# A change to a kernel

A Trainium2 kernel in Tile for eight cores. Each change is traced through the code before it is run; then its result is given, and at the end why.

## The inputs

From the reference program:

~~~python
D_MODEL = 1024
BATCH = 1
SEQ = 512
DEPTH = 2
N_MIXERS = 2
N_RET = (DEPTH + 1) // 2
N_LRU = DEPTH // 2
RET_HEADS = D_MODEL // 256
RET_DK = 256
RET_DV = 2 * RET_DK
RET_QK_W = RET_HEADS * RET_DK
RET_V_W = RET_HEADS * RET_DV
RET_CHUNK = 128
ROPE_BASE = 10000.0
LRU_WIDTH = 1536
LRU_BLOCK = 256
LRU_BLOCKS = LRU_WIDTH // LRU_BLOCK
LRU_CONV = 4
LRU_C = 8.0
D_FF = ((8 * D_MODEL // 3 + 255) // 256) * 256
NORM_EPS = 1e-6
kernel_name = "hybrid_retention_rglru_sandwich"
_drawn_inputs = setup_float32
def setup_float32(seed: int = 0) -> dict:
    key = jax.random.key(0)
    ks = jax.random.split(key, 16)
    f32 = jnp.float32
    def normal(k, shape, fan_in):
        return jax.random.normal(k, shape, f32) * (fan_in ** -0.5)
    x = jax.random.normal(ks[0], (BATCH, SEQ, D_MODEL), f32)
    ret_w_in = normal(ks[1], (N_RET, D_MODEL, 2 * RET_QK_W + 2 * RET_V_W), D_MODEL)
    ret_w_out = normal(ks[2], (N_RET, RET_V_W, D_MODEL), RET_V_W)
    lru_w_in = normal(ks[3], (N_LRU, D_MODEL, 2 * LRU_WIDTH), D_MODEL)
    lru_conv_w = normal(ks[4], (N_LRU, LRU_CONV, LRU_WIDTH), LRU_CONV)
    lru_conv_b = 0.01 * jax.random.normal(ks[5], (N_LRU, LRU_WIDTH), f32)
    lru_gate_w = normal(ks[6], (N_LRU, 2, LRU_BLOCKS, LRU_BLOCK, LRU_BLOCK), LRU_BLOCK)
    lru_gate_b = 0.01 * jax.random.normal(ks[7], (N_LRU, 2, LRU_BLOCKS, LRU_BLOCK), f32)
    a0 = jax.random.uniform(ks[8], (N_LRU, LRU_WIDTH), f32, minval=0.9, maxval=0.999)
    lru_a_param = jnp.log(a0) - jnp.log1p(-a0)
    lru_w_out = normal(ks[9], (N_LRU, LRU_WIDTH, D_MODEL), LRU_WIDTH)
    norm_g = 1.0 + 0.02 * jax.random.normal(ks[10], (DEPTH, 4, D_MODEL), f32)
    ffn_w_in = normal(ks[11], (DEPTH, D_MODEL, 2 * D_FF), D_MODEL)
    ffn_w_out = normal(ks[12], (DEPTH, D_FF, D_MODEL), D_FF)
    return {"x": x, "ret_w_in": ret_w_in, "ret_w_out": ret_w_out,
            "lru_w_in": lru_w_in, "lru_conv_w": lru_conv_w, "lru_conv_b": lru_conv_b,
            "lru_gate_w": lru_gate_w, "lru_gate_b": lru_gate_b, "lru_a_param": lru_a_param,
            "lru_w_out": lru_w_out, "norm_g": norm_g,
            "ffn_w_in": ffn_w_in, "ffn_w_out": ffn_w_out}
def setup_float32(seed=0):
    import zlib
    import numpy as np
    out = dict(_drawn_inputs(seed))
    spreads = {}
    factors = {'lru_gate_b': 22.854}
    for name, (base, spread) in spreads.items():
        noise = np.random.default_rng([zlib.crc32(name.encode()), seed]).standard_normal(out[name].shape)
        drawn = base * np.exp(spread * noise) if base else spread * noise
        out[name] = __import__('jax').numpy.asarray(drawn.astype(out[name].dtype))
    for name, factor in factors.items():
        out[name] = (out[name] * factor).astype(out[name].dtype)
    return out
def setup_inputs():
    return {k: jnp.asarray(v).astype(jnp.bfloat16) for k, v in setup_float32(0).items()}
~~~

## The kernel

This version passes the check below. Parts that the changes do not touch are left out, as marked.

~~~python
import math
import numpy as np
import ml_dtypes
import concourse.bass as bass
from concourse import mybir
from concourse.libnrt import PhysicalAddress, get_dma_mask_from_physical, logical_to_physical_core_id
BF = mybir.dt.bfloat16
F32 = mybir.dt.float32
ACT = mybir.ActivationFunctionType
ALU = mybir.AluOpType
EPS = 1e-6
D = 1024
T4 = ("core_b", "hbm")
def input_shard_spec():
    return {
        "ret_w_out": (None, T4, None),
        "ffn_w_out": (None, T4, None),
    }
def phys_of(arm, r):
    base = arm.logical - arm.logical % 8
    return logical_to_physical_core_id(base + r, node_id_4=arm.pa.node_id, trn_type="TRN2")
def p2p(tc, cc, plan):
    for arm in tc.SwitchCoreId([mybir.EngineType.Pool]):
        me = arm.logical % 8
        src = arm.pa.phys
        items = plan(me)
        legal = []
        for (r, dst, s, ne, sem) in items:
            pd = phys_of(arm, r)
            legal.append((pd, get_dma_mask_from_physical(src, pd) if pd != src else 0xFFFF))
        taken, masks = 0, [0] * len(items)
        for i in sorted(range(len(items)), key=lambda i: bin(legal[i][1]).count("1")):
            free = [e for e in range(16) if (legal[i][1] & ~taken) >> e & 1][: items[i][3]]
            assert len(free) == items[i][3]
            masks[i] = sum(1 << e for e in free)
            taken |= masks[i]
        ts = []
        for i, (r, dst, s, ne, sem) in enumerate(items):
            pa = PhysicalAddress.from_phys(legal[i][0])
            ts.append(bass.RemoteDMATransfer(
                dma_engine_mask=masks[i], src=s,
                dst=bass.Dst(dst, rid=pa.rid, pnc=pa.pnc, write_sem=sem.sem)))
        if ts:
            cc.remote_dma_fused(ts)
def host_tables():
    bf = ml_dtypes.bfloat16
    L = np.zeros((128, 4, 128), np.float32)
# ... lines 48 to 97 left out
MAGIC = float(0x5F3759DF)
I32 = mybir.dt.int32
MANUAL = (mybir.EngineType.PE, mybir.EngineType.Activation, mybir.EngineType.DVE,
          mybir.EngineType.Pool, mybir.EngineType.SP)
def kernel(tc, ins, outs):
# ... lines 103 to 109 left out
    f_a = pid_a % 4
    p_a = pid_a // 4
    ds = bass.ds
    V, S, G = nc.vector, nc.scalar, nc.gpsimd
    last = {}
    def mm(*a, **k):
        i = nc.tensor.matmul(*a, **k)
        last["pe"] = i
        return i
    def dma(gate=False, **k):
        i = nc.sync.dma_start(**k)
        if gate and "pe" in last:
            tc.add_manual_dep(i.ins, last["pe"].ins.name,
                              mybir.DependencyInfo(mybir.DependencyClass.Sync, mybir.DependencyReason.DATA), reason="pace")
        return i
    def bc(ap, n, pos):
        sh = list(ap.shape)
        sh.insert(pos, n)
        return ap.unsqueeze(pos).to_broadcast(sh)
    with tc.sbuf_pool(name="wp", bufs=1) as wp, tc.sbuf_pool(name="sp", bufs=1) as sp, \
            tc.sbuf_pool(name="tmp", bufs=2) as tp, \
            tc.psum_pool(name="pa", bufs=4) as pa_, tc.psum_pool(name="po", bufs=2) as po_, \
            tc.psum_pool(name="pm", bufs=2) as pm_, tc.manual_schedule(engines=set(MANUAL)):
        def big(shape=(128, 512), dt=F32):
            return pa_.tile(list(shape), dt, name="pbig", tag="pbig")
        def misc(shape, dt=F32):
            return pm_.tile(shape, dt, name="pmisc", tag="pmisc")
        fin = [sp.tile([128, 8, 256], BF, name=f"fin{c}") for c in range(2)]
        xs = [fin[0][:, 4 * c:4 * c + 4, :].rearrange("p a b -> p (a b)") for c in range(2)]
        x2 = ins["x"][0]
        tabA = sp.tile([128, 189], BF, name="tabA")
        grows = sp.tile([64, 128], BF, name="grows")
        xr = sp.tile([64, D], BF, name="xr")
        prow = sp.tile([96, 128], BF, name="prow")
        tabC = sp.tile([128, 642], F32, name="tabC")
        tabB = sp.tile([128, 1280], BF, name="tabB")
        dma(out=xs[0], in_=x2[ds(p * 128, 128), :])
        sdma = S.dma_start
        sdma(out=tabA[:], in_=tab["A"][ds(pid_a, 1), :, :])
        sdma(out=xs[1], in_=x2[ds((3 - p_a) * 128, 128), :])
        sdma(out=grows[:], in_=ins["norm_g"].rearrange("l j (k c) -> (l j k) c", c=128))
        rw = ins["ret_w_in"][0].rearrange("(k p) c -> p k c", p=128)
        wret = wp.tile([128, 8 * 1536], BF, name="wret", tag="W1")
        rofs = [0]
        def load_w(ncols, off):
            t = wret[:, 8 * rofs[0]:8 * (rofs[0] + ncols)].rearrange("p (k c) -> p k c", k=8)
            rofs[0] += ncols
            for i in range(0, 8, 4):
                dma(out=t[:, i:i + 4, :], in_=rw[:, i:i + 4, ds(off, ncols)])
            return t
        wk = load_w(256, 1024 + f * 256)
        dma(out=tabC[:], in_=tab["C"][ds(pid, 1), :, :])
        wv = load_w(512, 2048 + f * 512)
        wq = load_w(256, f * 256)
        dma(out=tabB[:], in_=tab["B"][ds(pid, 1), :, :])
        wg = load_w(512, 4096 + f * 512)
        for c in range(2):
            sdma(out=xr[32 * c:32 * c + 32, :], in_=x2[ds((p_a if c == 0 else 3 - p_a) * 128 + f_a * 32, 32), :])
        sdma(out=prow[0:48, :], in_=ins["lru_conv_w"][0].rearrange("j (k c) -> (j k) c", c=128))
        sdma(out=prow[48:60, :], in_=ins["lru_conv_b"].rearrange("j (k c) -> (j k) c", c=128))
        sdma(out=prow[60:84, :], in_=ins["lru_gate_b"][0].rearrange("g n (k c) -> (g n k) c", c=128))
        sdma(out=prow[84:96, :], in_=ins["lru_a_param"].rearrange("j (k c) -> (j k) c", c=128))
        wro = wp.tile([128, 4, D], BF, name="wro", tag="wro")
        ro = ins["ret_w_out"][0].rearrange("(k p) c -> p k c", p=128)
        for k in range(0, 4, 2):
            dma(out=wro[:, k:k + 2, :], in_=ro[:, k:k + 2, :])
        wf = [None, None]
        def ffn_in_pieces(l):
            wi = wp.tile([128, 8, 1408], BF, name=f"wfi{l}")
            wt = wp.tile([128, 8, 128], BF, name=f"wft{l}", tag="wft")
            wf[l] = [wi, None, wt]
            src = ins["ffn_w_in"][l].rearrange("(k p) c -> p k c", p=128)
            for k in range(0, 8, 2):
                for o, so in ((0, f * 704), (704, f * 704 + 2816)):
                    yield dma(gate=True, out=wi[:, k:k + 2, o:o + 704], in_=src[:, k:k + 2, ds(so, 704)])
            G.tensor_copy(wt[:, :, 0:64], wi[:, :, 640:704])
            G.tensor_copy(wt[:, :, 64:128], wi[:, :, 1344:1408])
        def ffn_out_pieces(l):
            woA = wp.tile([128, 4, D], BF, name=f"wfoA{l}", tag="wro")
            woB = wp.tile([128, 2, D], BF, name=f"wfoB{l}", tag="wfoB")
            wf[l][1] = lambda k: woA[:, k, :] if k < 4 else woB[:, k - 4, :]
            so = ins["ffn_w_out"][l]
            for k in range(0, 4, 2):
                yield dma(gate=True, out=woA[:, k:k + 2, :], in_=so[128 * k:128 * k + 256, :].rearrange("(k p) c -> p k c", p=128))
            yield dma(gate=True, out=woB[:, 0, :], in_=so[512:640, :])
            yield dma(gate=True, out=woB[0:64, 1, :], in_=so[640:704, :])
# ... lines 196 to 200 left out
        def lru_pieces():
            wlru = wp.tile([128, 12 * 1024], BF, name="wlru", tag="W1")
            wu = wlru[:, 0:4096].rearrange("p (k c) -> p k c", k=8)
            wy = wlru[:, 4096:7168].rearrange("p (k c) -> p k c", k=8)
            wlo = wlru[:, 7168:10240].rearrange("p (k c) -> p k c", k=3)
            wgF = wlru[:, 10240:11264].rearrange("p (g k c) -> p g k c", g=2, k=2)
            wgH = wlru[:, 11264:11776].rearrange("p (g k c) -> p g k c", g=2, k=2)
            lru.update(wu=wu, wy=wy, wlo=wlo, wgF=wgF, wgH=wgH)
            lw = ins["lru_w_in"][0].rearrange("(k p) c -> p k c", p=128)
            gw = ins["lru_gate_w"][0]
            lo = ins["lru_w_out"][0]
            for k in range(0, 8, 4):
                dma(gate=True, out=wu[:, k:k + 4, 0:256], in_=lw[:, k:k + 4, ds(cF + 1536, 256)])
                yield
                dma(gate=True, out=wu[:, k:k + 4, 256:384], in_=lw[:, k:k + 4, ds(cHo + 1536, 128)])
                dma(gate=True, out=wu[:, k:k + 4, 384:512], in_=lw[:, k:k + 4, ds(cHx + 1536, 128)])
                yield
            for k in range(0, 8, 4):
                dma(gate=True, out=wy[:, k:k + 4, 0:256], in_=lw[:, k:k + 4, ds(cF, 256)])
                dma(gate=True, out=wy[:, k:k + 4, 256:384], in_=lw[:, k:k + 4, ds(cHo, 128)])
                yield
            for g in range(2):
                dma(gate=True, out=wgF[:, g, :, :], in_=gw[g, ds(Fb, 1), :, :].rearrange("o (k p) c -> p (o k) c", p=128))
                dma(gate=True, out=wgH[:, g, 0, :], in_=gw[g, ds(Hb, 1), ds(fo * 128, 128), ds(fo * 128, 128)].rearrange("o p c -> p (o c)"))
                dma(gate=True, out=wgH[:, g, 1, :], in_=gw[g, ds(Hb, 1), ds(128 - fo * 128, 128), ds(fo * 128, 128)].rearrange("o p c -> p (o c)"))
                yield
            dma(gate=True, out=wlo[:, 0:2, :], in_=lo[ds(cF, 256), :].rearrange("(k p) c -> p k c", p=128))
            yield
            dma(gate=True, out=wlo[:, 2, :], in_=lo[ds(cHo, 128), :])
            yield
        gpost = sp.tile([128, 256], BF, name="gpost")
        def gpost_pieces():
            for q in range(4):
                dma(gate=True, out=gpost[32 * q:32 * q + 32, :],
                    in_=ins["norm_g"][1, 3:4, 256 * q:256 * q + 256].broadcast_to([32, 256]))
            yield
        def chain(*gens):
            for g in gens:
                yield from g
        def pump(gen, n=1):
            for _ in range(n):
                next(gen, None)
        kT_o = sp.tile([128, 2, 256], BF, name="kT_o")
        v_o = sp.tile([128, 2, 512], BF, name="v_o")
        rsb = [[sp.tile([128, D], BF, name=f"rs{b}{c}") for c in range(2)] for b in range(2)]
        hTa = [[sp.tile([128, 4, 8, 32], BF, name=f"hTa{b}{c}") for c in range(2)] for b in range(2)]
        halo = [sp.tile([128, 8, 3], BF, name=f"halo{c}") for c in range(2)]
        cin = [sp.tile([128, 3], F32, name=f"cin{c}") for c in range(2)]
        dummy = [sp.tile([128, 6], BF, name=f"dummy{c}") for c in range(2)]
        onesD = sp.tile([128, 128], BF, name="onesD")
        onesF = sp.tile([128, 128], F32, name="onesF")
        G.memset(onesD[:], 1.0 / D)
        G.memset(onesF[:], 1.0)
        c16 = sp.tile([128, 1], F32, name="c16")
        G.memset(c16[:], 1.0 / 16.0)
        shared = dummy + [kT_o, v_o] + [t for r in rsb for t in r] + [t for r in hTa for t in r] + halo + cin + fin
        ident = tabA[:, 0:128]
        S4 = tabA[:, 128:160]
# ... lines 259 to 261 left out
        Bq = tabC[:, 514:642]
        Lm = tabB[:, 768:1280].rearrange("p (q c) -> p q c", q=4)
        def rsqrt(src, n, name):
            v = tp.tile([128, n], F32, name=f"nv{n}", bufs=3)
            y = tp.tile([128, n], F32, name=f"ny{n}", bufs=3)
            t = tp.tile([128, n], F32, name=f"nt{n}", bufs=2)
            V.tensor_scalar(v[:], src, EPS, None, ALU.add)
            V.tensor_scalar(y[:].bitcast(I32), v[:].bitcast(I32), -0.5, MAGIC, ALU.mult, ALU.add)
            for _ in range(2):
                V.tensor_tensor(t[:], y[:], y[:], ALU.mult)
                V.scalar_tensor_tensor(t[:], t[:], -0.5, v[:], ALU.mult, ALU.mult)
                V.scalar_tensor_tensor(y[:], t[:], 1.5, y[:], ALU.add, ALU.mult)
            return y
        with tc.collective(replica_groups=[list(range(8))], shared_outs=[t[:] for t in shared], sems=22) as cc:
            sems = list(cc.sems)
            new_sem = lambda: sems.pop(0)
            hT0 = fin[1]
            gT = sp.tile([128, 64], F32, name="gT")
            rst = [None, None]
            ss = [tp.tile([128, 1], F32, name="ss") for c in range(2)]
            def xtr(c):
                pt = big((128, 8, 128), BF)
                for k in range(8):
                    nc.tensor.transpose(pt[:, k, :], xs[c][:, 128 * k:128 * k + 128], ident)
                if c == 0:
                    pg = misc([128, 64], BF)
                    nc.tensor.transpose(pg[:], grows[:], tabA[0:64, 0:64])
                    V.tensor_copy(gT[:], pg[:])
                V.tensor_tensor(hT0[:, 0:5, 128 * c:128 * c + 128], pt[:, 0:5, :], bc(gT[:, 0:5], 128, 2), ALU.mult)
                for k in range(5, 8):
                    S.activation(hT0[:, k, 128 * c:128 * c + 128], pt[:, k, :], ACT.Identity, scale=gT[:, k:k + 1])
            def xstat(c):
                junk = tp.tile([128, D], BF, name="junk", tag="part")
                S.activation(junk[:], xs[c], ACT.Square, scale=1.0 / 32.0, accum_out=ss[c][:])
            def xrstd(c):
                rst[c] = rsqrt(ss[c][:], 1, "x")
            xstat(0)
            xtr(0)
            xtr(1)
            xstat(1)
            def proj_fm(w):
                ps = big((128, 2, 256))
                for m in range(2):
                    for k in range(8):
                        mm(ps[:, m, :], w[:, k, 128 * m:128 * m + 128], hT0[:, k, :], start=(k == 0), stop=(k == 7))
                return ps
            def rope(ps, name):
                t1 = tp.tile([128, 2, 256], F32, name="rt1", tag="th")
                t2 = tp.tile([128, 2, 256], F32, name="rt2", tag="th")
                V.tensor_tensor(t1[:], ps[:], bc(cosr[:], 2, 1), ALU.mult)
                V.tensor_tensor(t2[:], ps[:], bc(sinr[:], 2, 1), ALU.mult)
                o = sp.tile([128, 2, 256], BF, name=name, tag="xn1" + ("0" if name == "kT" else "1"))
                V.tensor_tensor(o[:, 0, :], t1[:, 0, :], t2[:, 1, :], ALU.subtract)
                V.tensor_tensor(o[:, 1, :], t2[:, 0, :], t1[:, 1, :], ALU.add)
                return o
# ... lines 317 to 320 left out
            for c in range(2):
                dg = tp.tile([128, 128], F32, name="dg", tag="hs")
                V.tensor_scalar(dg[:], ident, rst[c][:], None, ALU.mult)
                mm(pr[:, 128 * c:128 * c + 128], onesF[:], dg[:], start=True, stop=True)
            cosr = sp.tile([128, 256], F32, name="cosr", tag="xn00")
            sinr = sp.tile([128, 256], F32, name="sinr", tag="xn01")
# ... lines 327 to 331 left out
            def proj_tm(w, c):
                ps = big()
                for k in range(8):
                    mm(ps[:], hT0[:, k, 128 * c:128 * c + 128], w[:, k, :], start=(k == 0), stop=(k == 7))
                return ps
            v = sp.tile([128, 2, 512], BF, name="v", tag="h1")
            for c in range(2):
                ps = proj_tm(wv, c)
                S.activation(v[:, c, :], ps[:], ACT.Identity, scale=rst[c][:])
            s2 = new_sem()
            p2p(tc, cc, lambda me: [((me + 4) % 8, v_o[:], v[:], 8, s2)])
            pq = proj_fm(wq)
            qT = rope(pq, "qT")
            px = big((128, 8, 64), BF)
            for k in range(8):
                nc.tensor.transpose(px[:, k, :], xr[:, 128 * k:128 * k + 128], tabA[0:64, 0:64])
            xT = sp.tile([128, 8, 64], BF, name="xT")
            S.copy(xT[:], px[:])
            xres = [xT[:, :, 0:32], xT[:, :, 32:64]]
            pv = misc([128, 29])
            mm(pv[:], prow[:], sel, start=True, stop=True)
            prm = sp.tile([128, 29], F32, name="prm")
            S.copy(prm[:], pv[:])
            tapcol = lambda j, i: prm[:, 2 * j + i:2 * j + i + 1] if i < 2 else prm[:, 8 + 4 * (i - 2) + j:9 + 4 * (i - 2) + j]
            ab = sp.tile([128, 3], F32, name="ab")
            S.activation(ab[:], prm[:, 26:29], ACT.Abs)
            S.activation(ab[:], ab[:], ACT.Exp, scale=-1.0)
            S.activation(ab[:], ab[:], ACT.Ln, bias=1.0)
            sg = sp.tile([128, 2, 512], BF, name="sg")
            def gproj(c):
                ps = proj_tm(wg, c)
                S.activation(sg[:, c, :], ps[:], ACT.Silu, scale=rst[c][:])
            gproj(0)
            cc.wait_inc(s, 8, acquire=[kT_o[:]], expected_ns=2500)
            P1 = sp.tile([128, 2, 256], BF, name="P1")
            P2 = sp.tile([128, 2, 128], BF, name="P2")
            srcs = [(kT, 0), (kT_o, 0), (kT, 1), (kT_o, 1)]
            for i in (0, 1, 2, 3):
                kt, c = srcs[i]
                n = 256 if i < 2 else 128
                ps = big((128, n))
                for m in range(2):
                    mm(ps[:], kt[:, m, 128 * c:128 * c + 128], qT[:, m, 256 - n:256], start=(m == 0), stop=(m == 1))
                dst = P1[:, i, :] if i < 2 else P2[:, i - 2, :]
                off = 256 * i if i < 2 else 512 + 128 * (i - 2)
                V.tensor_tensor(dst, ps[:], tabB[:, off:off + n], ALU.mult)
            cc.wait_inc(s2, 8, acquire=[v_o[:]], expected_ns=2500)
            def av(c):
                po = big()
                terms = [(P1[:, 0, 128 * c:128 * c + 128], v[:, 0, :])]
                if c == 1:
                    terms.append((P2[:, 0, :], v[:, 1, :]))
                terms.append((P1[:, 1, 128 * c:128 * c + 128], v_o[:, 0, :]))
                if c == 1:
                    terms.append((P2[:, 1, :], v_o[:, 1, :]))
                for i, (l, r) in enumerate(terms):
                    mm(po[:], l, r, start=(i == 0), stop=(i == len(terms) - 1))
                st = tp.tile([128, 6], F32, name="bst")
                V.bn_stats(st[:], po[:])
                mv = tp.tile([128, 2], F32, name="bmv")
                V.bn_aggr(mv[:], st[:])
                rr = rsqrt(mv[:, 1:2], 1, "ln")
                on = tp.tile([128, 512], BF, name="on", tag="pn")
                V.tensor_scalar(on[:], po[:], mv[:, 0:1], rr[:], ALU.subtract, ALU.mult)
                og = tp.tile([128, 512], BF, name="og", tag="ub")
                V.tensor_tensor(og[:], on[:], sg[:, c, :], ALU.mult)
                return og
            def out_proj(lhs, w, nk, dst, klast=128):
                pt = tp.tile([128, D], BF, name="part")
                for h in range(2):
                    ps = po_.tile([128, 512], F32, name="pout", tag="pout")
# ... lines 403 to 417 left out
            def finish_attn(c, og):
                pt = misc([128, 4, 128], BF)
                for i in range(4):
                    nc.tensor.transpose(pt[:, i, :], og[:, 128 * i:128 * i + 128], ident)
                ogT = tp.tile([128, 4, 128], BF, name="ogT", tag="xg")
                S.copy(ogT[:, 0:2, :], pt[:, 0:2, :])
                V.tensor_copy(ogT[:, 2:4, :], pt[:, 2:4, :])
                yield from out_proj(lambda k: ogT[:, k, :], lambda k: wro[:, k, :], 4, rsb[0][c])
            def post(b, c, g1, g2, dst, with_halo=False):
                rs = rsb[b % 2][c]
                cc.wait_inc(rs_sem.pop(0), 16, acquire=[rs[:]], expected_ns=2200)
                ps = misc([128, 320])
                pmv = ps[:, 0:256].rearrange("p (k t) -> p k t", k=8)
                for k in range(8):
                    mm(pmv[:, k, :], rs[:, 128 * k:128 * k + 128], S4, start=True, stop=True)
                sq = tp.tile([128, 8, 32], BF, name="sq")
                S.activation(sq[:], pmv, ACT.Square)
                mg = tp.tile([128, 8, 32], F32, name="mg")
                V.tensor_tensor(mg[:], pmv, bc(gT[:, g1:g1 + 8], 32, 2), ALU.mult)
                yield
                for k in range(8):
                    mm(ps[:, 256:288], onesD[:], sq[:, k, :], start=(k == 0), stop=(k == 7))
                r = rsqrt(ps[:, 256:288], 32, "p")
                V.tensor_tensor(mg[:], mg[:], bc(r[:], 8, 1), ALU.mult)
                xn = sp.tile([128, 8, 32], F32, name=f"xn{b}{c}", tag=f"xn{b}{c}")
                V.tensor_tensor(xn[:], mg[:], xres[c], ALU.add)
                xres[c] = xn[:]
                sq2 = tp.tile([128, 8, 32], BF, name="sq2")
                S.activation(sq2[:], xn[:], ACT.Square)
                xg = tp.tile([128, 8, 32], F32, name="xg")
                V.tensor_tensor(xg[:], xn[:], bc(gT[:, g2:g2 + 8], 32, 2), ALU.mult)
                yield
                for k in range(8):
                    mm(ps[:, 288:320], onesD[:], sq2[:, k, :], start=(k == 0), stop=(k == 7))
                r2 = rsqrt(ps[:, 288:320], 32, "p")
                hs = tp.tile([128, 8, 32], BF, name="hs")
                V.tensor_tensor(hs[:], xg[:], bc(r2[:], 8, 1), ALU.mult)
                s = new_sem()
                if with_halo:
                    hh = tp.tile([128, 8, 3], BF, name="hh")
                    V.tensor_copy(hh[:], hs[:, :, 29:32])
                    sh = new_sem()
                    def plan(me):
                        o = [((me // 4) * 4 + j, dst[:, me % 4], hs[:], 2, s) for j in range(4)]
                        if me % 4 == 3:
                            o += [((1 - me // 4) * 4 + j, halo[c][:], hh[:], 2, sh) for j in range(4)]
                        return o
                    p2p(tc, cc, plan)
                    ag_wait[c] = [(s, 8, dst), (sh, 2, halo[c])]
                else:
                    p2p(tc, cc, lambda me: [((me // 4) * 4 + j, dst[:, me % 4], hs[:], 4, s) for j in range(4)])
                    ag_wait[c] = [(s, 16, dst)]
                yield
            ag_wait = [None, None]
            def gathered(c):
                for (s, n, t) in ag_wait[c]:
                    cc.wait_inc(s, n, acquire=[t[:]], expected_ns=2200)
            def ffn(l, c, hT, dst):
                wi, wo, wt = wf[l]
                gathered(c)
                hv = lambda k: hT[:, :, k, :]
                act = tp.tile([128, 6, 128], BF, name="act")
                for tiles in ((0, 1, 2), (3, 4)):
                    n = len(tiles)
                    pgt = big((128, n, 128))
                    put = big((128, n, 128))
                    for i, m in enumerate(tiles):
                        for (d_, off) in ((pgt, 0), (put, 704)):
                            for k in range(8):
                                mm(d_[:, i, :], wi[:, k, off + 128 * m:off + 128 * m + 128], hv(k), start=(k == 0), stop=(k == 7))
                        if i == n - 1:
                            sgt = tp.tile([128, n, 128], BF, name=f"sgt{n}")
                            S.activation(sgt[:], pgt[:], ACT.Silu)
                            V.tensor_tensor(act[:, tiles[0]:tiles[0] + n, :], put[:], sgt[:], ALU.mult)
                        yield
                ptl = big((128, 128))
                for k in range(8):
                    mm(ptl[:], wt[:, k, :], hv(k), start=(k == 0), stop=(k == 7))
                stl = tp.tile([128, 128], BF, name="stl")
                S.activation(stl[0:64, :], ptl[0:64, :], ACT.Silu)
                V.tensor_tensor(act[0:64, 5, :], ptl[64:128, :], stl[0:64, :], ALU.mult)
                yield
                yield from out_proj(lambda k: act[:, k, :], wf[l][1], 6, dst, klast=64)
            dgc = sp.tile([128, 16, 128], BF, name="dgc")
            def conv_diags():
                for i in range(4):
                    for j in range(4):
                        G.tensor_scalar(dgc[:, 4 * i + j, :], ident, tapcol(j, i), None, ALU.mult)
            hb = sp.tile([128, 6], F32, name="hb")
            nsp = sp.tile([128, 3], F32, name="nsp")
            def lru_params():
                V.tensor_scalar(hb[:], prm[:, 20:26], 0.5, None, ALU.mult)
                V.tensor_scalar(nsp[:], prm[:, 26:29], -1.0, 0.0, ALU.mult, ALU.max)
                V.tensor_tensor(nsp[:], nsp[:], ab[:], ALU.add)
                V.tensor_scalar(nsp[:], nsp[:], -4.0, None, ALU.mult)
            upre = [sp.tile([128, 4, 131], BF, name=f"upre{c}") for c in range(2)]
            hfin = [None, None]
            def lru_block(c, hT, dst):
                wu, wy, wgF, wgH = lru["wu"], lru["wy"], lru["wgF"], lru["wgH"]
                gathered(c)
                hv = lambda k: hT[:, :, k, :]
                pu = big((128, 4, 128))
                ph = misc([128, 4, 3])
                for i in range(4):
# ... lines 522 to 531 left out
                else:
                    ht = tp.tile([128, 4, 3], F32, name="ht")
                    V.tensor_scalar(ht[:], upre[0][:, :, 128:131], m01[:, 1:2], None, ALU.mult)
                    V.scalar_tensor_tensor(up[:, :, 0:3], ph[:], m01[:, 0:1], ht[:], ALU.mult, ALU.add)
                yield
                pc = big((128, 4, 128))
                for i in range(4):
                    for j in range(4):
                        mm(pc[:, i, :], dgc[:, 4 * i + j, :], up[:, i, j:j + 128], start=(j == 0), stop=(j == 3))
                ub = tp.tile([128, 4, 128], BF, name="ub")
                for i in range(4):
                    if i % 2 == 0:
                        S.activation(ub[:, i, :], pc[:, i, :], ACT.Identity, bias=prm[:, 16 + i:17 + i])
                    else:
                        V.tensor_scalar(ub[:, i, :], pc[:, i, :], prm[:, 16 + i:17 + i], None, ALU.add)
                yield
                th = tp.tile([128, 6, 128], F32, name="th")
                for g in range(2):
                    pz = big((128, 3, 128))
                    for m in range(3):
                        for k in range(2):
                            if m < 2:
                                l, r = wgF[:, g, k, 128 * m:128 * m + 128], ub[:, k, :]
                            else:
                                l, r = wgH[:, g, k, :], ub[:, 2 + k, :]
                            mm(pz[:, m, :], l, r, start=(k == 0), stop=(k == 1))
                    for m in range(3):
                        S.activation(th[:, 3 * g + m, :], pz[:, m, :], ACT.Tanh, scale=0.5, bias=hb[:, 3 * g + m:3 * g + m + 1])
                yield
                py = big((128, 3, 128))
                for i in range(3):
                    for k in range(8):
                        mm(py[:, i, :], wy[:, k, 128 * i:128 * i + 128], hv(k), start=(k == 0), stop=(k == 7))
                yield
                a = tp.tile([128, 3, 128], F32, name="a", bufs=1)
                for m in range(3):
                    S.activation(a[:, m, :], th[:, m, :], ACT.Exp, scale=nsp[:, m:m + 1], bias=nsp[:, m:m + 1])
                y2 = tp.tile([128, 3, 128], F32, name="y2", bufs=1)
                S.activation(y2[:], py[:], ACT.Square)
                sw = tp.tile([128, 3, 128], F32, name="sw", bufs=1)
                V.scalar_tensor_tensor(sw[:], a[:], 1.0 - 2.0 ** -24, a[:], ALU.min, ALU.mult)
                V.tensor_scalar(y2[:], y2[:], 0.044715, 1.0, ALU.mult, ALU.add)
                V.tensor_tensor(y2[:], y2[:], py[:], ALU.mult)
                S.activation(y2[:], y2[:], ACT.Tanh, scale=math.sqrt(2.0 / math.pi))
                S.activation(sw[:], sw[:], ACT.Sqrt, scale=-1.0 / 16.0, bias=c16[:])
                iu = tp.tile([128, 3, 128], F32, name="iu", bufs=1)
                V.scalar_tensor_tensor(iu[:], th[:, 3:6, :], 1.0, ub[:, 0:3, :], ALU.add, ALU.mult)
                yb = tp.tile([128, 3, 128], BF, name="yb")
                V.scalar_tensor_tensor(yb[:], y2[:], 1.0, py[:], ALU.add, ALU.mult)
                bb = tp.tile([128, 3, 128], F32, name="bb", bufs=1)
                V.tensor_tensor(bb[:], sw[:], iu[:], ALU.mult)
                h1 = tp.tile([128, 3, 128], F32, name="h1", bufs=1)
                if c == 0:
                    ini = [0.0] * 3
                else:
                    i1 = tp.tile([128, 3], F32, name="i1")
                    V.tensor_scalar(i1[:], hfin[0][:, :, 127], m01[:, 1:2], None, ALU.mult)
                    ini = [i1[:, m:m + 1] for m in range(3)]
                for m in range(3):
                    V.tensor_tensor_scan(h1[:, m, :], a[:, m, :], bb[:, m, :], ini[m], ALU.mult, ALU.add)
                hend = tp.tile([128, 3], F32, name="hend")
                V.tensor_copy(hend[:], h1[:, :, 127])
                s = new_sem()
                p2p(tc, cc, lambda me: [((me + 4) % 8, cin[c][:], hend[:], 8, s)])
                yield
                cc.wait_inc(s, 8, acquire=[cin[c][:]], expected_ns=2000)
                i2 = tp.tile([128, 3], F32, name="i2")
                if c == 0:
                    V.tensor_scalar(i2[:], cin[0][:], m01[:, 1:2], None, ALU.mult)
                else:
                    V.scalar_tensor_tensor(i2[:], cin[1][:], m01[:, 0:1], i1[:], ALU.mult, ALU.add)
                h2 = sp.tile([128, 3, 128], F32, name=f"h2{c}", tag=f"h{c}")
                for m in range(3):
                    V.tensor_tensor_scan(h2[:, m, :], a[:, m, :], bb[:, m, :], i2[:, m:m + 1], ALU.mult, ALU.add)
                hfin[c] = h2
                hy = tp.tile([128, 3, 128], BF, name="hy")
# ... lines 608 to 610 left out
            identF = sp.tile([128, 128], F32, name="identF")
            xq = [None, None]
            def residual_tm(c):
                pt = misc([128, 2, 128])
                xv = xres[c].rearrange("p (q u) t -> p u q t", u=2)
                tmp = tp.tile([128, 2, 4, 32], F32, name="xqt", tag="mg")
# ... lines 617 to 619 left out
                t = sp.tile([128, 256], F32, name=f"xq{c}")
                S.copy(t[:], pt[:].rearrange("p u d -> p (u d)"))
                xq[c] = t
            def last_post(c):
# ... lines 624 to 628 left out
                junk = tp.tile([128, 256], BF, name="junk2")
                sl = tp.tile([128, 1], F32, name="ss2")
                S.activation(junk[:], ps[:, 0:256], ACT.Square, accum_out=sl[:])
                t = tp.tile([128, 256], F32, name="pn")
# ... lines 633 to 636 left out
                xo = tp.tile([128, 256], BF, name="xo")
# ... lines 638 to 641 left out
                p2p(tc, cc, lambda me: [] if me == 0 else [(0, fin[c][:, slot(me), :], xo[:], 2, s)]
                    + [(me, dummy[c][:, 2 * i:2 * i + 2], xo[:, 0:2], n, s) for i, n in enumerate((8, 4, 2))])
                V.tensor_copy(fin[c][:, z, :], xo[:])
                yield
                others = [fin[c][:, 1:8, :]] if c == 0 else [fin[c][:, 0:4, :], fin[c][:, 5:8, :]]
                cc.wait_inc(s, 14, acquire=others + [dummy[c][:]], expected_ns=2500)
                row = 256 * c
                for q in range(4):
                    eng = nc.sync if q % 2 == 0 else nc.scalar
                    eng.dma_start(
                        out=out[0, row:row + 256, 256 * q:256 * q + 256].rearrange("(r t) c -> t r c", t=32),
                        in_=fin[c][32 * q:32 * q + 32, :, :])
                yield
            W0 = chain(ffn_in_pieces(0), ffn_out_pieces(0))
            W1 = chain(lru_pieces())
            W2 = chain(gpost_pieces(), ffn_in_pieces(1), ffn_out_pieces(1))
            adv = lambda g, n=1: [next(g, None) for _ in range(n)]
            og0 = av(0)
            pump(W0, 4)
            gproj(1)
            og1 = av(1)
            pump(W0, 4)
            A0, A1 = finish_attn(0, og0), finish_attn(1, og1)
            adv(A0)
            adv(A0)
            adv(A1)
            adv(A1)
            lru_params()
            pump(W0, 9)
            conv_diags()
            G.tensor_copy(identF[:], ident)
            P0, P1_ = post(0, 0, 8, 16, hTa[0][0]), post(0, 1, 8, 16, hTa[0][1])
            adv(P0, 3)
            adv(P1_, 3)
            F0 = ffn(0, 0, hTa[0][0], rsb[1][0])
            F1 = ffn(0, 1, hTa[0][1], rsb[1][1])
            for _ in range(8):
                adv(F0)
                pump(W1)
            Q0 = post(1, 0, 24, 32, hTa[1][0], True)
            adv(F1)
            pump(W1)
            adv(F1)
            pump(W1)
            adv(F1)
            pump(W1)
# ... lines 688 to 690 left out
            adv(F1, 2)
            pump(W1)
            adv(Q0)
            adv(F1)
            pump(W1, 8)
            adv(F1)
            R0, R1 = lru_block(0, hTa[1][0], rsb[0][0]), lru_block(1, hTa[1][1], rsb[0][1])
            Q1 = post(1, 1, 24, 32, hTa[1][1], True)
            adv(R0)
            pump(W2, 2)
            adv(R0)
            adv(Q1)
            adv(R0)
            pump(W2)
            adv(Q1)
            adv(R0)
            pump(W2, 2)
            adv(R0)
            adv(Q1)
            adv(R1)
            pump(W2, 2)
            adv(R0)
            adv(R0, 2)
            pump(W2, 2)
            adv(R1)
            adv(R1)
            adv(R1)
            pump(W2, 1)
            T0 = post(2, 0, 40, 48, hTa[0][0])
            adv(R1)
            adv(T0, 3)
            adv(R1)
            adv(R1, 2)
            pump(W2, 9)
            residual_tm(0)
            T1 = post(2, 1, 40, 48, hTa[0][1])
# ... lines 727 to 746 left out
~~~

## The check

Each version is built for the chip and then run in the instruction-level simulator with its race detector on. The run must end, and the outputs must be finite and agree with the reference within bounds. A version can fail by a data race, a semaphore race, a deadlock, NaN or inf, wrong values, a read of memory that it has not written, or a refusal by the build. The simulator fills memory that was never written with NaN and refuses most reads of bytes that still belong to an earlier tile. Tile gives a tile its slot at its first write; tiles of one tag take their slots in the order in which the code first writes them, while other ready work may be reordered; a deadlock over slots is found when the kernel is built.

## Change 1, to the kernel above

~~~diff
--- before.py
+++ after.py
@@ -134,8 +134,10 @@
             return pa_.tile(list(shape), dt, name="pbig", tag="pbig")
         def misc(shape, dt=F32):
             return pm_.tile(shape, dt, name="pmisc", tag="pmisc")
+        S.preload_act_table_set("natural_log_exp_and_others")
         fin = [sp.tile([128, 8, 256], BF, name=f"fin{c}") for c in range(2)]
-        xs = [fin[0][:, 4 * c:4 * c + 4, :].rearrange("p a b -> p (a b)") for c in range(2)]
+        xs_t = sp.tile([128, 2, D], BF, name="xs", tag="dgc")
+        xs = [xs_t[:, c, :] for c in range(2)]
         x2 = ins["x"][0]
         tabA = sp.tile([128, 189], BF, name="tabA")
         grows = sp.tile([64, 128], BF, name="grows")
@@ -163,16 +165,16 @@
         wq = load_w(256, f * 256)
         dma(out=tabB[:], in_=tab["B"][ds(pid, 1), :, :])
         wg = load_w(512, 4096 + f * 512)
-        for c in range(2):
-            sdma(out=xr[32 * c:32 * c + 32, :], in_=x2[ds((p_a if c == 0 else 3 - p_a) * 128 + f_a * 32, 32), :])
-        sdma(out=prow[0:48, :], in_=ins["lru_conv_w"][0].rearrange("j (k c) -> (j k) c", c=128))
-        sdma(out=prow[48:60, :], in_=ins["lru_conv_b"].rearrange("j (k c) -> (j k) c", c=128))
-        sdma(out=prow[60:84, :], in_=ins["lru_gate_b"][0].rearrange("g n (k c) -> (g n k) c", c=128))
-        sdma(out=prow[84:96, :], in_=ins["lru_a_param"].rearrange("j (k c) -> (j k) c", c=128))
         wro = wp.tile([128, 4, D], BF, name="wro", tag="wro")
         ro = ins["ret_w_out"][0].rearrange("(k p) c -> p k c", p=128)
         for k in range(0, 4, 2):
             dma(out=wro[:, k:k + 2, :], in_=ro[:, k:k + 2, :])
+        for c in range(2):
+            dma(out=xr[32 * c:32 * c + 32, :], in_=x2[ds((p if c == 0 else 3 - p) * 128 + f * 32, 32), :])
+        dma(out=prow[0:48, :], in_=ins["lru_conv_w"][0].rearrange("j (k c) -> (j k) c", c=128))
+        dma(out=prow[48:60, :], in_=ins["lru_conv_b"].rearrange("j (k c) -> (j k) c", c=128))
+        dma(out=prow[60:84, :], in_=ins["lru_gate_b"][0].rearrange("g n (k c) -> (g n k) c", c=128))
+        dma(out=prow[84:96, :], in_=ins["lru_a_param"].rearrange("j (k c) -> (j k) c", c=128))
         wf = [None, None]
         def ffn_in_pieces(l):
             wi = wp.tile([128, 8, 1408], BF, name=f"wfi{l}")
@@ -252,7 +254,11 @@
         G.memset(onesD[:], 1.0 / D)
         G.memset(onesF[:], 1.0)
         c16 = sp.tile([128, 1], F32, name="c16")
-        G.memset(c16[:], 1.0 / 16.0)
+        G.memset(c16[:], 1.0)
+        epsc = sp.tile([128, 1], F32, name="epsc")
+        G.memset(epsc[:], EPS)
+        for c in range(2):
+            G.memset(fin[c][:], 0.0)
         shared = dummy + [kT_o, v_o] + [t for r in rsb for t in r] + [t for r in hTa for t in r] + halo + cin + fin
         ident = tabA[:, 0:128]
         S4 = tabA[:, 128:160]
@@ -262,22 +268,19 @@
         Bq = tabC[:, 514:642]
         Lm = tabB[:, 768:1280].rearrange("p (q c) -> p q c", q=4)
         def rsqrt(src, n, name):
-            v = tp.tile([128, n], F32, name=f"nv{n}", bufs=3)
-            y = tp.tile([128, n], F32, name=f"ny{n}", bufs=3)
-            t = tp.tile([128, n], F32, name=f"nt{n}", bufs=2)
-            V.tensor_scalar(v[:], src, EPS, None, ALU.add)
-            V.tensor_scalar(y[:].bitcast(I32), v[:].bitcast(I32), -0.5, MAGIC, ALU.mult, ALU.add)
-            for _ in range(2):
-                V.tensor_tensor(t[:], y[:], y[:], ALU.mult)
-                V.scalar_tensor_tensor(t[:], t[:], -0.5, v[:], ALU.mult, ALU.mult)
-                V.scalar_tensor_tensor(y[:], t[:], 1.5, y[:], ALU.add, ALU.mult)
+            y = tp.tile([128, n], F32, name=f"ny{n}", bufs=4)
+            S.activation(y[:], src, ACT.Ln, bias=epsc[:])
+            S.activation(y[:], y[:], ACT.Exp, scale=-0.5)
             return y
         with tc.collective(replica_groups=[list(range(8))], shared_outs=[t[:] for t in shared], sems=22) as cc:
             sems = list(cc.sems)
             new_sem = lambda: sems.pop(0)
-            hT0 = fin[1]
+            W0 = chain(ffn_in_pieces(0), ffn_out_pieces(0))
+            W1 = chain(lru_pieces())
+            hT0 = sp.tile([128, 8, 256], BF, name="hT0", tag="h0")
             gT = sp.tile([128, 64], F32, name="gT")
             rst = [None, None]
+            nrst = [tp.tile([128, 1], F32, name="nrst") for c in range(2)]
             ss = [tp.tile([128, 1], F32, name="ss") for c in range(2)]
             def xtr(c):
                 pt = big((128, 8, 128), BF)
@@ -295,6 +298,10 @@
                 S.activation(junk[:], xs[c], ACT.Square, scale=1.0 / 32.0, accum_out=ss[c][:])
             def xrstd(c):
                 rst[c] = rsqrt(ss[c][:], 1, "x")
+                V.tensor_scalar(nrst[c][:], rst[c][:], -1.0, None, ALU.mult)
+            warm = big((128, 128))
+            for _ in range(60):
+                nc.tensor.matmul(warm[:], onesD[:], onesD[:], start=True, stop=True)
             xstat(0)
             xtr(0)
             xtr(1)
@@ -338,10 +345,12 @@
             for c in range(2):
                 ps = proj_tm(wv, c)
                 S.activation(v[:, c, :], ps[:], ACT.Identity, scale=rst[c][:])
+            pump(W0, 2)
             s2 = new_sem()
             p2p(tc, cc, lambda me: [((me + 4) % 8, v_o[:], v[:], 8, s2)])
             pq = proj_fm(wq)
             qT = rope(pq, "qT")
+            pump(W0, 2)
             px = big((128, 8, 64), BF)
             for k in range(8):
                 nc.tensor.transpose(px[:, k, :], xr[:, 128 * k:128 * k + 128], tabA[0:64, 0:64])
@@ -356,12 +365,17 @@
             ab = sp.tile([128, 3], F32, name="ab")
             S.activation(ab[:], prm[:, 26:29], ACT.Abs)
             S.activation(ab[:], ab[:], ACT.Exp, scale=-1.0)
-            S.activation(ab[:], ab[:], ACT.Ln, bias=1.0)
+            S.activation(ab[:], ab[:], ACT.Ln, bias=c16[:])
             sg = sp.tile([128, 2, 512], BF, name="sg")
             def gproj(c):
                 ps = proj_tm(wg, c)
-                S.activation(sg[:, c, :], ps[:], ACT.Silu, scale=rst[c][:])
+                e = tp.tile([128, 512], F32, name="eg0", tag="th")
+                S.activation(e[:], ps[:], ACT.Exp, scale=nrst[c][:])
+                S.activation(e[:], e[:], ACT.Ln, bias=c16[:])
+                S.activation(e[:], e[:], ACT.Exp, scale=-1.0)
+                V.scalar_tensor_tensor(sg[:, c, :], ps[:], rst[c][:], e[:], ALU.mult, ALU.mult)
             gproj(0)
+            pump(W0, 4)
             cc.wait_inc(s, 8, acquire=[kT_o[:]], expected_ns=2500)
             P1 = sp.tile([128, 2, 256], BF, name="P1")
             P2 = sp.tile([128, 2, 128], BF, name="P2")
@@ -472,12 +486,20 @@
             def gathered(c):
                 for (s, n, t) in ag_wait[c]:
                     cc.wait_inc(s, n, acquire=[t[:]], expected_ns=2200)
+            def silu_mul(dst, g, u, shape):
+                e = tp.tile([128] + shape[1:], F32, name="eg", tag="E")
+                ev = e[0:shape[0]]
+                S.activation(ev, g, ACT.Exp, scale=-1.0)
+                S.activation(ev, ev, ACT.Ln, bias=c16[0:shape[0]])
+                S.activation(ev, ev, ACT.Exp, scale=-1.0)
+                V.tensor_tensor(ev, ev, g, ALU.mult)
+                V.tensor_tensor(dst, u, ev, ALU.mult)
             def ffn(l, c, hT, dst):
                 wi, wo, wt = wf[l]
                 gathered(c)
                 hv = lambda k: hT[:, :, k, :]
                 act = tp.tile([128, 6, 128], BF, name="act")
-                for tiles in ((0, 1, 2), (3, 4)):
+                for tiles in ((0, 1), (2, 3), (4,)):
                     n = len(tiles)
                     pgt = big((128, n, 128))
                     put = big((128, n, 128))
@@ -486,30 +508,28 @@
                             for k in range(8):
                                 mm(d_[:, i, :], wi[:, k, off + 128 * m:off + 128 * m + 128], hv(k), start=(k == 0), stop=(k == 7))
                         if i == n - 1:
-                            sgt = tp.tile([128, n, 128], BF, name=f"sgt{n}")
-                            S.activation(sgt[:], pgt[:], ACT.Silu)
-                            V.tensor_tensor(act[:, tiles[0]:tiles[0] + n, :], put[:], sgt[:], ALU.mult)
+                            silu_mul(act[:, tiles[0]:tiles[0] + n, :], pgt[:], put[:], [128, n, 128])
                         yield
                 ptl = big((128, 128))
                 for k in range(8):
                     mm(ptl[:], wt[:, k, :], hv(k), start=(k == 0), stop=(k == 7))
-                stl = tp.tile([128, 128], BF, name="stl")
-                S.activation(stl[0:64, :], ptl[0:64, :], ACT.Silu)
-                V.tensor_tensor(act[0:64, 5, :], ptl[64:128, :], stl[0:64, :], ALU.mult)
+                silu_mul(act[0:64, 5, :], ptl[0:64, :], ptl[64:128, :], [64, 128])
                 yield
                 yield from out_proj(lambda k: act[:, k, :], wf[l][1], 6, dst, klast=64)
-            dgc = sp.tile([128, 16, 128], BF, name="dgc")
+            dgc = None
             def conv_diags():
+                nonlocal dgc
+                dgc = sp.tile([128, 16, 128], BF, name="dgc", tag="dgc")
                 for i in range(4):
                     for j in range(4):
                         G.tensor_scalar(dgc[:, 4 * i + j, :], ident, tapcol(j, i), None, ALU.mult)
             hb = sp.tile([128, 6], F32, name="hb")
             nsp = sp.tile([128, 3], F32, name="nsp")
             def lru_params():
-                V.tensor_scalar(hb[:], prm[:, 20:26], 0.5, None, ALU.mult)
+                V.tensor_scalar(hb[:], prm[:, 20:26], -1.0, None, ALU.mult)
                 V.tensor_scalar(nsp[:], prm[:, 26:29], -1.0, 0.0, ALU.mult, ALU.max)
                 V.tensor_tensor(nsp[:], nsp[:], ab[:], ALU.add)
-                V.tensor_scalar(nsp[:], nsp[:], -4.0, None, ALU.mult)
+                V.tensor_scalar(nsp[:], nsp[:], -8.0, None, ALU.mult)
             upre = [sp.tile([128, 4, 131], BF, name=f"upre{c}") for c in range(2)]
             hfin = [None, None]
             def lru_block(c, hT, dst):
@@ -545,9 +565,11 @@
                     else:
                         V.tensor_scalar(ub[:, i, :], pc[:, i, :], prm[:, 16 + i:17 + i], None, ALU.add)
                 yield
-                th = tp.tile([128, 6, 128], F32, name="th")
+                ez = []
                 for g in range(2):
                     pz = big((128, 3, 128))
+                    e = tp.tile([128, 3, 128], F32, name="ez", tag="th")
+                    ez.append(e)
                     for m in range(3):
                         for k in range(2):
                             if m < 2:
@@ -556,30 +578,29 @@
                                 l, r = wgH[:, g, k, :], ub[:, 2 + k, :]
                             mm(pz[:, m, :], l, r, start=(k == 0), stop=(k == 1))
                     for m in range(3):
-                        S.activation(th[:, 3 * g + m, :], pz[:, m, :], ACT.Tanh, scale=0.5, bias=hb[:, 3 * g + m:3 * g + m + 1])
+                        S.activation(e[:, m, :], pz[:, m, :], ACT.Exp, scale=-1.0, bias=hb[:, 3 * g + m:3 * g + m + 1])
+                    if g == 0:
+                        S.activation(e[:], e[:], ACT.Ln, bias=c16[:])
+                        S.activation(e[:], e[:], ACT.Exp, scale=-1.0)
+                a = tp.tile([128, 3, 128], F32, name="a", bufs=1)
+                for m in range(3):
+                    S.activation(a[:, m, :], ez[0][:, m, :], ACT.Exp, scale=nsp[:, m:m + 1])
+                sw = tp.tile([128, 3, 128], F32, name="sw", bufs=1)
+                iu = ez[1]
+                V.tensor_scalar(iu[:], iu[:], 1.0, None, ALU.add)
+                V.reciprocal(iu[:], iu[:])
+                V.scalar_tensor_tensor(sw[:], a[:], 1.0 - 2.0 ** -24, a[:], ALU.min, ALU.mult)
+                S.activation(sw[:], sw[:], ACT.Ln, scale=-1.0, bias=c16[:])
+                S.activation(sw[:], sw[:], ACT.Exp, scale=0.5)
+                V.tensor_tensor(iu[:], iu[:], ub[:, 0:3, :], ALU.mult)
+                bb = tp.tile([128, 3, 128], F32, name="bb", bufs=1)
+                V.tensor_tensor(bb[:], sw[:], iu[:], ALU.mult)
                 yield
                 py = big((128, 3, 128))
                 for i in range(3):
                     for k in range(8):
                         mm(py[:, i, :], wy[:, k, 128 * i:128 * i + 128], hv(k), start=(k == 0), stop=(k == 7))
                 yield
-                a = tp.tile([128, 3, 128], F32, name="a", bufs=1)
-                for m in range(3):
-                    S.activation(a[:, m, :], th[:, m, :], ACT.Exp, scale=nsp[:, m:m + 1], bias=nsp[:, m:m + 1])
-                y2 = tp.tile([128, 3, 128], F32, name="y2", bufs=1)
-                S.activation(y2[:], py[:], ACT.Square)
-                sw = tp.tile([128, 3, 128], F32, name="sw", bufs=1)
-                V.scalar_tensor_tensor(sw[:], a[:], 1.0 - 2.0 ** -24, a[:], ALU.min, ALU.mult)
-                V.tensor_scalar(y2[:], y2[:], 0.044715, 1.0, ALU.mult, ALU.add)
-                V.tensor_tensor(y2[:], y2[:], py[:], ALU.mult)
-                S.activation(y2[:], y2[:], ACT.Tanh, scale=math.sqrt(2.0 / math.pi))
-                S.activation(sw[:], sw[:], ACT.Sqrt, scale=-1.0 / 16.0, bias=c16[:])
-                iu = tp.tile([128, 3, 128], F32, name="iu", bufs=1)
-                V.scalar_tensor_tensor(iu[:], th[:, 3:6, :], 1.0, ub[:, 0:3, :], ALU.add, ALU.mult)
-                yb = tp.tile([128, 3, 128], BF, name="yb")
-                V.scalar_tensor_tensor(yb[:], y2[:], 1.0, py[:], ALU.add, ALU.mult)
-                bb = tp.tile([128, 3, 128], F32, name="bb", bufs=1)
-                V.tensor_tensor(bb[:], sw[:], iu[:], ALU.mult)
                 h1 = tp.tile([128, 3, 128], F32, name="h1", bufs=1)
                 if c == 0:
                     ini = [0.0] * 3
@@ -593,6 +614,15 @@
                 V.tensor_copy(hend[:], h1[:, :, 127])
                 s = new_sem()
                 p2p(tc, cc, lambda me: [((me + 4) % 8, cin[c][:], hend[:], 8, s)])
+                y2 = tp.tile([128, 3, 128], F32, name="y2", tag="E")
+                S.activation(y2[:], py[:], ACT.Square)
+                V.tensor_scalar(y2[:], y2[:], 0.044715, 1.0, ALU.mult, ALU.add)
+                V.tensor_tensor(y2[:], y2[:], py[:], ALU.mult)
+                S.activation(y2[:], y2[:], ACT.Exp, scale=-2.0 * math.sqrt(2.0 / math.pi))
+                S.activation(y2[:], y2[:], ACT.Ln, bias=c16[:])
+                S.activation(y2[:], y2[:], ACT.Exp, scale=-1.0)
+                yb = tp.tile([128, 3, 128], BF, name="yb")
+                V.tensor_tensor(yb[:], y2[:], py[:], ALU.mult)
                 yield
                 cc.wait_inc(s, 8, acquire=[cin[c][:]], expected_ns=2000)
                 i2 = tp.tile([128, 3], F32, name="i2")
@@ -652,27 +682,27 @@
                         out=out[0, row:row + 256, 256 * q:256 * q + 256].rearrange("(r t) c -> t r c", t=32),
                         in_=fin[c][32 * q:32 * q + 32, :, :])
                 yield
-            W0 = chain(ffn_in_pieces(0), ffn_out_pieces(0))
-            W1 = chain(lru_pieces())
             W2 = chain(gpost_pieces(), ffn_in_pieces(1), ffn_out_pieces(1))
             adv = lambda g, n=1: [next(g, None) for _ in range(n)]
             og0 = av(0)
-            pump(W0, 4)
             gproj(1)
             og1 = av(1)
-            pump(W0, 4)
             A0, A1 = finish_attn(0, og0), finish_attn(1, og1)
             adv(A0)
             adv(A0)
+            pump(W0)
             adv(A1)
+            pump(W0)
             adv(A1)
             lru_params()
-            pump(W0, 9)
-            conv_diags()
             G.tensor_copy(identF[:], ident)
             P0, P1_ = post(0, 0, 8, 16, hTa[0][0]), post(0, 1, 8, 16, hTa[0][1])
-            adv(P0, 3)
+            adv(P0)
+            adv(P0)
+            adv(P0)
+            pump(W0, 9)
             adv(P1_, 3)
+            conv_diags()
             F0 = ffn(0, 0, hTa[0][0], rsb[1][0])
             F1 = ffn(0, 1, hTa[0][1], rsb[1][1])
             for _ in range(8):
@@ -698,15 +728,15 @@
             Q1 = post(1, 1, 24, 32, hTa[1][1], True)
             adv(R0)
             pump(W2, 2)
+            adv(Q1)
             adv(R0)
             adv(Q1)
             adv(R0)
+            adv(Q1)
             pump(W2)
-            adv(Q1)
             adv(R0)
             pump(W2, 2)
             adv(R0)
-            adv(Q1)
             adv(R1)
             pump(W2, 2)
             adv(R0)
@@ -715,7 +745,7 @@
             adv(R1)
             adv(R1)
             adv(R1)
-            pump(W2, 1)
+            pump(W2, 2)
             T0 = post(2, 0, 40, 48, hTa[0][0])
             adv(R1)
             adv(T0, 3)
~~~

### Trace

1. Hunks in order.
 - An ACT table preload is added. `xs` moves from `fin[0]` to `xs_t`, tag "dgc", 4096 B.
 - `xr` and `prow` loads move from ACT to SP, with `p`, `f` for `p_a`, `f_a`.
 - `c16` becomes 1.0, `epsc` is new, and `fin` is zeroed on Pool.
 - `rsqrt` becomes Ln and Exp, with `ny` at 4 bufs.
 - `W0` and `W1` are created earlier; `hT0` gets tag "h0"; `nrst` is new; 60 warm matmuls go to a pbig tile.
 - `pump(W0, ...)` is placed among the projections: 2, 2, 4.
 - Every Silu, Tanh and Sqrt shown is rebuilt from Exp and Ln. New tiles are `eg0` and `ez` (tag "th"), `eg` and `y2` (tag "E").
 - FFN tile groups become (0,1), (2,3), (4).
 - `dgc` is created inside `conv_diags`.
 - LRU gates, `a`, `sw` and `bb` move into the third stage; gelu follows the `hend` send.
 - The final sequence moves pumps, `conv_diags` and two `adv(Q1)`.

2. `fin` no longer receives `xs` or `hT0`. Does the final store then read unwritten bytes? Cores other than 0 receive no `fin` data, yet `in_=fin[c][32 * q:32 * q + 32, :, :]` covers all eight slots. `G.memset(fin[c][:], 0.0)` writes all eight on both tiles on every core. It stands before `tc.collective(... shared_outs=...)`, and peers send `xo` only at the end, after exchanges that both groups of four take part in and that follow core 0's own sends. Written, and early.

3. "dgc": `xs_t` is 2·1024·2 = 4096 B and `dgc` 16·128·2 = 4096 B. The printed readers of `xs` are `xtr` and `xstat`; the first write of `dgc` is in `conv_diags` after both early posts. `nonlocal dgc` finds `dgc = None` in `kernel`, and `lru_block` starts after `conv_diags()`, so it does not see None. "h0": `hT0` (4096 B) is last read by `gproj(1)`; `h20` is first written in the sixth stage of R0. Neither slot wait forms a cycle.

4. Space. "h0" grows by 2560 B from 1536. "th" falls from 2·3072 to 2·2048. "E" adds 2·1536, while old `y2` and `iu` (1536 each) and `sgt3`, `sgt2`, `stl` (3072 in all) go. The `v` and `t` tiles of `rsqrt` go as well. The total shrinks.

5. Algebra of the LRU. Old: `exp(nsp*th + nsp)` with nsp = -4·softplus is exp(-8·softplus·sigmoid). New: `ez[0]` is exp(-ln(1 + exp(-z - b))), the sigmoid, with nsp = -8·softplus and hb = -b. Equal. The old scaling was sqrt((1-a²)/16), times 2·sigmoid·u, times 2·gelu: factor 1/4·2·2 = 1. New factors are all 1. The gelu exponent -2·sqrt(2/π) gives sigmoid(2w), which equals (1 + tanh w)/2. Values agree.

6. Could Ln or Exp yield NaN or inf? For `sw`, a is below 1 since softplus is about 0.001 or more and the gate biases are of order 0.23; `ALU.min` holds a = 1 to an argument of 2^-24, still positive. The gelu exponent reaches 88 only for py near -10, while normalised inputs and fan-in weights give roughly unit spread. For Silu, exp(-x) with |x| around 6 is some hundreds. Ln of 1 plus that is finite. `rsqrt` takes a mean of squares or a variance plus `EPS`. `c16` is written by Pool with 1.0 before any bias use, and its printed Sqrt user is gone. No NaN source appears.

7. Operand rules. In `gproj`, `V.scalar_tensor_tensor(sg, ps, rst, e)` has one PSUM tensor. In `silu_mul`, `(ev, ev, g)` and `(dst, u, ev)` each have one. For the tail, `u` is `ptl[64:128]` in PSUM and `ev` starts at partition 0 in SBUF. The Trainium skill's VectorE page restricts two SBUF tensor inputs in different quadrants; here there is only one SBUF input. `c16[0:64]` matches `ev`. The PSUM page's limit of one PSUM tensor input per VectorE instruction is kept.

8. `ny1` with 4 bufs: `rst[0]`, `rst[1]`, then `rr` of av(0) and of av(1), at most two of them live at once. `nrst` has two tiles in two slots, each written in `xrstd` before `gproj`. "th": rope takes two twice, then `eg0` twice, each finished before reuse; `ez` is two per block, last read at `bb` in the same stage.

9. `a` and `bb` have one buffer and are now written in stage 3. Does R1 stage 3 collide with R0's second scan? Order: R0 five times, R1 once, R0 (stage 6, with the `h2` scans), R0 twice, then R1 stages 2 to 4. R0's last read is issued before R1's first write. `py` is read through stage 5 only, and pbig has four slots, so R1's `pu` finds one.

10. FFN: groups of 2, 2, 1 still yield once per tile, five in all, so F0 and F1 advance counts hold. `pgt` and `put` are at most 1 KiB, one bank each. Each accumulation group stops before the next starts in that bank. The warm tile is written by PE only, from `onesD` memset earlier.

11. Q1 has three yields and gets three advances, the last before `adv(R1)`, so `ag_wait[1]` is set for `gathered(1)`. Its PSUM tile spans R0 stages 2 and 3, which allocate only pbig, so two pmisc slots suffice.

12. `pump(W0)` after A0: is a slot overwritten? Eight input pieces are spent by 2+2+4. The ninth trip does the two `wt` copies and starts `woA`, tag "wro", one buffer, before `adv(A1)` reads `wro`. `woA` must wait for release of `wro`, which depends on every accessor, A1's matmuls included. So the SP queue stalls there. Does A1 need anything behind it on SP? Its inputs are `og1` (P1, P2, v, v_o, sg), `ident` and `wro`, all loaded by DMAs issued earlier or computed from what those brought. The DMA's own gate names A0's last matmul, and the tenth piece's gate names A1's first half; both run on PE. Pool's `wt` copies wait on `wfi0` DMAs issued earlier, so sends behind them go on. Parts of `out_proj` are left out, but its printed operands do not come from later SP loads. A stall, not a cycle.

13. The moved `xr` and `prow` loads precede every gated DMA on SP, and their readers `px` and `pv` come later. The W2 cumulative count becomes 11 at the last moved pump: `woA1` waits for F1, already issued in full.

14. Nothing found breaks a value or an order. The riskiest access is the early first write of `woA` over `wro`; it is closed by the release that waits for A1's matmuls, which need nothing from SP behind that write. The remaining doubt is how the build orders that slot wait, and the left-out lines. The forecast is a pass.

Verdict before the run: it passes the check (chance of passing: 80 in 100).

### Result

The version passed the check.

## Why change 1 passed

A near version read memory that it had not written, or went out of bounds:

~~~text
concourse.bass_interp.WorkerFailure: Worker process crashed during simulation: 2 (exit code 1), 3 (exit code 1), 4 (exit code 1), 5 (exit code 1), 6 (exit code 1), 7 (exit code 1), 8 (exit code 1)
Worker 2 raised RuntimeError: Attempt to read data for sbuf tensor fin0_119 (id: 6) accessed memory that's partially uninitialized
(The other workers' errors are in this exception's `raised`, and on stderr.)
~~~

From that version to this one:

~~~diff
--- before.py
+++ after.py
@@ -258,4 +258,6 @@
         epsc = sp.tile([128, 1], F32, name="epsc")
         G.memset(epsc[:], EPS)
+        for c in range(2):
+            G.memset(fin[c][:], 0.0)
         shared = dummy + [kT_o, v_o] + [t for r in rsb for t in r] + [t for r in hTa for t in r] + halo + cin + fin
         ident = tabA[:, 0:128]
~~~

The easiest place to break is `in_=fin[c][32 * q:32 * q + 32, :, :]`, which every core runs over all eight slots. The sends `(0, fin[c][:, slot(me), :], xo[:], 2, s)` fill `fin` on core 0 only. Elsewhere `V.tensor_copy(fin[c][:, z, :], xo[:])` writes one slot.

In the kernel before the change, the rest was covered by accident: `xs` loaded all eight slots of `fin[0]`, and `hT0 = fin[1]` filled the other tile. The change moves both to `xs_t` and a tile of tag "h0", so both covers vanish. `G.memset(fin[c][:], 0.0)` replaces them.

The near version differs only by that loop. Its message names `fin0_119` as partially uninitialized, with workers 2 to 8 crashed and worker 1 not listed. That fits seven cores holding one written slot and core 0 holding eight; the reading instruction, likely this store, is not named. `fin[1]` has the same gap; no run shows it.

The rule, that a version can fail by a read of memory that it has not written, comes from the check and the message. The values agree as well: Exp with Ln rebuilds each sigmoid but the input gate's, which takes Exp, an add of 1 and `V.reciprocal(iu[:], iu[:])`, and the factors 1/4, 2 and 2 of the old form become 1, 1 and 1.

On a chip. No chip run of this version is shown, and a pass in the simulator leaves that open.

The trace in hindsight. The forecast was right. Step 2 decided it: it asked whether the store reads unwritten slots and closed the question with the memset, the very line the near version lacks. Step 1 is wrong in two details that do not touch the verdict. Not every Tanh becomes Exp and Ln, since the input gate `ez[1]` uses Exp and `V.reciprocal`. The gate activations also were in their stage before the change; only `a`, `sw`, `iu` and `bb` move into it. Step 12 guessed that A0 and A1 need nothing hidden in the left-out part of `out_proj`, and step 13's "already issued in full" for F1 rests partly on left-out advances. The pass settles step 14's doubt over the slot wait of `woA` on "wro": the build found no deadlock there. The recounts hold: 2+2+4 input pieces, 11 pumps of W2, five yields for the tile groups, and 4096 B for each sharer of "dgc".

To carry over. When scratch data is moved out of a buffer that receives remote writes, check on every core, not only the receiving one, that each slot its later full-width read covers still has a writer.
